# A change to a kernel

A Trainium2 kernel in Tile. Each change is traced through the code before it is run; then its result is given, and at the end why.

## The inputs

From the reference program:

~~~python
D_MODEL = 1024
BATCH = 1
SEQ = 512
DEPTH = 1
GM_WIDTH = D_MODEL // 2
GM_GROUPS = 8
GM_CHUNK = 128
DIL_PAIRS = ((128, 1), (512, 4), (2048, 16))
N_DIL = len(DIL_PAIRS)
HEADS_PER_GROUP = 8
HEAD_DIM = 64
ATT_WIDTH = HEADS_PER_GROUP * HEAD_DIM
N_ATT_HEADS = N_DIL * HEADS_PER_GROUP
ATT_BLOCK = 128
NEG_INF = -1e30
REL_BUCKETS = 32
REL_MAX_EXACT = 16
REL_MAX_DIST = 2048
N_EXPERTS = 32
TOP_K = 4
D_EXPERT = D_MODEL
SWIGLU_LIMIT = 7.0
SWIGLU_ALPHA = 1.702
MOE_BLOCK = 128
DN_ALPHA = (2 * DEPTH) ** 0.25
DN_BETA = (8 * DEPTH) ** -0.25
LN_EPS = 1e-5
UV_COLS = 2 * GM_WIDTH
QKV_COLS = N_DIL * 3 * ATT_WIDTH
GATE_COLS = 2 * D_MODEL
IN_COLS = UV_COLS + QKV_COLS + GATE_COLS
_first_inputs = first_inputs
_narrow_inputs = first_inputs
GRID_W = 64
CTX_LEN = 256
M_HEADS = 4
M_DH = 128
M_W = M_HEADS * M_DH
M_CHUNK = 128
CONV_W = 3
N_GATES = 4 * M_HEADS
A_HEADS = 8
A_KV = 2
A_REP = A_HEADS // A_KV
A_DH = 64
A_W = A_HEADS * A_DH
A_KVW = A_KV * A_DH
Q_BLOCK = 128
def setup_inputs(seed=0):
    out = dict(first_inputs(seed))
    for name, value in second_inputs(seed + 1).items():
        if name != "x":
            out[name + "_2"] = value
    return out
def setup_inputs(seed=0):
    import zlib
    import numpy as np
    out = dict(_drawn_inputs(seed))
    spreads = {}
    factors = {'conv_b_2': 64.0, 'mh_norm_w_2': 3.776}
    for name, (base, spread) in spreads.items():
        noise = np.random.default_rng([zlib.crc32(name.encode()), seed]).standard_normal(out[name].shape)
        drawn = base * np.exp(spread * noise) if base else spread * noise
        out[name] = __import__('jax').numpy.asarray(drawn.astype(out[name].dtype))
    for name, factor in factors.items():
        out[name] = (out[name] * factor).astype(out[name].dtype)
    return out
~~~

## The kernel

This version passes the check below. Parts that the changes do not touch are left out, as marked.

~~~python
import numpy as np
from contextlib import ExitStack
import concourse.bass as bass
import concourse.tile as tile
from concourse import mybir
F32 = mybir.dt.float32
F32R = mybir.dt.float32r
BF = mybir.dt.bfloat16
I32 = mybir.dt.int32
U32 = mybir.dt.uint32
AF = mybir.ActivationFunctionType
OP = mybir.AluOpType
AX = mybir.AxisListType
PSUM = bass.MemoryType.PSUM
DRAM = bass.MemoryType.DRAM
T = 512
D = 1024
NB = 4
# ... lines 19 to 25 left out
def rsqrt(E, v, n, iters=4, np_=128):
# ... lines 27 to 40 left out
def ln_stats(E, srcs, eps=1e-5, np_=128):
# ... lines 42 to 45 left out
        st = p.tile([128, len(pieces), 6], F32, tag=f"ln_st{len(pieces)}", name="ln_st", bufs=3)[0:np_]
# ... lines 47 to 51 left out
    return mv, rsqrt(E, v, n, np_=np_)
def split(E, hi, lo, src, lo_eng=None, hi_eng=None):
    (hi_eng or E.nc.scalar.copy)(hi, src)
    (lo_eng or E.nc.vector).tensor_tensor(lo, src, hi, OP.subtract)
def row_bcast(E, pool, col, name, add=0.0):
# ... lines 57 to 62 left out
        ps = E.ps.tile([128, 512], F32, tag="ps", name="ps")
# ... lines 64 to 72 left out
        raw = E.wraw.tile([128, 2, D], F32, tag="wraw", name="graw")
        raw2 = E.wraw.tile([128, 2, D], F32, tag="wraw", name="graw2")
# ... lines 75 to 81 left out
def load_split(E, src, lo_eng=None):
    nc = E.nc
    raw = E.wraw.tile([128, 2048], F32, tag="wraw", name="wraw")
    nc.sync.dma_start(raw, src)
    hi = E.whi.tile([128, 2048], F32R, tag="whi", name="whi")
    lo = E.whi.tile([128, 2048], F32R, tag="wlo", name="wlo")
    split(E, hi, lo, raw, lo_eng)
    return hi, lo
def mm3(E, ps, a, b, start, stop):
    mm = E.nc.tensor.matmul
    mm(ps, a[0], b[0], start=start, stop=False)
    mm(ps, a[0], b[1], start=False, stop=False)
    mm(ps, a[1], b[0], start=False, stop=stop)
def gemm_A(E, pieces, xh, xl, evac, kt=8):
    w = 2048 // kt
    for c, src in enumerate(pieces):
        hi, lo = load_split(E, src)
        hi = hi.rearrange("p (k n) -> p k n", k=kt)
        lo = lo.rearrange("p (k n) -> p k n", k=kt)
        for t in range(w // 128):
            ps = E.ps.tile([128, 512], F32, tag="ps", name="psA")
# ... lines 103 to 106 left out
def gemm_B(E, pieces, lhs, evac, kt=8, nb=NB):
    per = kt // 4
    for c in range(len(pieces) // per):
        pss = [E.ps.tile([128, 512], F32, tag="ps", name="psB") for _ in range(nb)]
        for q in range(per):
            hi, lo = load_split(E, pieces[c * per + q])
            hi = hi.rearrange("p (k n) -> p k n", k=4)
            lo = lo.rearrange("p (k n) -> p k n", k=4)
# ... lines 115 to 120 left out
def block1(E, a, x1_out):
    nc, tc = E.nc, E.tc
    with ExitStack() as ctx:
        ent = ctx.enter_context
        E.wraw = ent(tc.tile_pool(name="wraw", bufs=3))
        E.whi = ent(tc.tile_pool(name="whi", bufs=2))
        E.work = ent(tc.tile_pool(name="work1", bufs=2))
        ps = E.ps = ent(tc.tile_pool(name="ps1", bufs=8, space=PSUM))
        keep = ent(tc.tile_pool(name="keep1", bufs=1))
        dr = ent(tc.tile_pool(name="dr1", bufs=1, space=DRAM))
# ... lines 131 to 148 left out
            p = ps.tile([128, T], F32, tag="ps", name="pt")
            for b in range(NB):
                nc.tensor.transpose(p[:, b * 128:(b + 1) * 128], x[:, b, j * 128:(j + 1) * 128], E.ident)
            f = work.tile([128, T], F32, tag="hf", name="hf")
# ... lines 153 to 167 left out
        for hf in range(2):
            src = a["gm_b_s"]
# ... lines 170 to 173 left out
        gemm_B(E, [win[i] for i in range(0, 2)], lambda k, b: (hh[:, k, b * 128:b * 128 + 128], hl[:, k, b * 128:b * 128 + 128]), ev_v)
# ... lines 175 to 177 left out
        gemm_A(E, [win[i] for i in range(2, 4)], hh, hl, ev_u)
# ... lines 179 to 187 left out
        gemm_A(E, [win[i] for i in range(4, 8)], hh, hl, ev_ga)
# ... lines 189 to 191 left out
            p = ps.tile([128, NB, 128], F32, tag="ps", name="psg")
# ... lines 193 to 197 left out
            s = work.tile([128, NB, 128], F32, tag="hf", name="sg")
# ... lines 199 to 216 left out
        for g in range(3):
            kw = 256 if g == 0 else 128
            W = kw + 128
# ... lines 220 to 222 left out
            p = ps.tile([128, 512], F32, tag="ps", name="psb")
            nc.tensor.matmul(p[0:8, 0:256], rb[:, g * 8:g * 8 + 8], oh[:, g, :], start=True, stop=True)
            nd, top, st = ((129, 255, 1), (128, 127, 1), (32, 127, 4))[g]
# ... lines 226 to 228 left out
            src = bass.AP(scr.tensor, scr.offset + 127, [[W - 1, 128], [128 * W, 8], [1, kw]])
# ... lines 230 to 235 left out
        for g in range(3):
            base = 8 + 6 * g
# ... lines 238 to 246 left out
            def lhs(k, b):
# ... lines 248 to 253 left out
            for hp in range(4):
                po = ps.tile([128, 512], F32, tag="ps", name="po")
                for i in range(2):
                    h = 2 * hp + i
                    r = slice(64 * i, 64 * i + 64)
                    for u0, nu, nk in batches:
                        kw = nk * 128
                        S = ps.tile([128, nu, kw], F32, tag="ps", name="S")
                        for ui in range(nu):
                            u = u0 + ui
                            k0 = u * 128 + 128 - kw
# ... lines 265 to 268 left out
                        L = work.tile([128, nu, kw], F32, tag="L", name="L")
# ... lines 270 to 276 left out
                        pt = ps.tile([128, nu, nk, 128], F32, tag="ps", name="pt")
# ... lines 278 to 280 left out
                        PT = work.tile([128, nu, nk, 128], F32, tag="PT", name="PT")
# ... lines 282 to 290 left out
        late = tc.alloc_tile_pool(name="late1", bufs=1)
# ... lines 292 to 295 left out
                p = ps.tile([8, T], F32, tag="ps", name="pst")
# ... lines 297 to 315 left out
        bl = late.tile([128, 4, T], F32R, name="bl")
        for hp in range(4):
            for g in range(3):
                p = ps.tile([128, T], F32, tag="ps", name="pw")
# ... lines 320 to 323 left out
            split(E, bh[:, hp, :], bl[:, hp, :], OT[0][:, hp, :])
        gts = {}
        def ev_gb(t, p):
            gts[t] = late.tile([128, T], F32, tag="gt", name="gt", bufs=4)
            nc.scalar.activation(gts[t], p, AF.Sigmoid)
        def ev_b(t, p):
            gt = gts.pop(t)
            nc.vector.tensor_tensor(gt, gt, p, OP.mult)
            nc.gpsimd.tensor_tensor(mg[:, t, :], mg[:, t, :], gt, OP.add)
        for i in range(4):
            gemm_A(E, [win[26 + i]], hh, hl, lambda t, p: ev_gb(2 * i + t, p))
            if i % 2:
                gemm_A(E, [a["wbb"][i // 2]], bh, bl, lambda t, p: ev_b(4 * (i // 2) + t, p), kt=4)
        gemv(E, a["wada"], scb, mod, 16, 32, bada)
        late.release()
        apool.release()
        hpool.release()
        fin = ent(tc.tile_pool(name="fin1", bufs=1))
        mh = fin.tile([128, 8, T], F32R, name="mh")
        ml = fin.tile([128, 8, T], F32R, name="ml")
        for j in range(8):
            split(E, mh[:, j, :], ml[:, j, :], mg[:, j, :])
        E.work = fin
# ... lines 347 to 353 left out
        def ev_o(c, b, p):
            s = slice(c * 512, c * 512 + 512)
            t = work.tile([128, 512], F32, tag="hf", name="t")
            nc.vector.tensor_tensor(t, p, g1b[:, s], OP.mult)
            nc.vector.scalar_tensor_tensor(xr[:, b, s], xr[:, b, s], ALPHA, t, op0=OP.mult, op1=OP.add)
# ... lines 359 to 379 stand in the diff
        sh2b = row_bcast(E, pre, mod[:, 24:32], "sh2b")
        z = pre.tile([128, D], F32, name="z")
        nc.gpsimd.memset(z, 0.0)
        for b in range(NB):
            nc.scalar.dma_start(yd[b * 128:(b + 1) * 128, :], z)
        h2 = pre.tile([128, NB, D], F32, name="h2")
        h2T = pre.tile([128, 8, T], F32, name="h2T")
        wr = pre.tile([128, 8, 32], F32, name="wr")
        nc.scalar.dma_start(wr, a["wrouter"])
# ... lines 389 to 394 stand in the diff
            for hf in range(2):
                nc.scalar.dma_start(braw[32 * hf:32 * hf + 32, :], a["bexp"][:, m, :])
            nc.scalar.copy(btmp, braw)
            nc.vector.tensor_copy(ball[0:32, m, :], btmp[0:32, :])
# ... lines 399 to 404 stand in the diff
                for j in range(4):
                    nc.tensor.transpose(p[:, j, :], h2[:, b, (j4 * 4 + j) * 128:(j4 * 4 + j + 1) * 128], E.ident)
                nc.scalar.copy(h2T[:, j4 * 4:j4 * 4 + 4, b * 128:b * 128 + 128], p)
        A = pre.tile([128, NB, 64], F32, name="A")
        W = pre.tile([128, NB, 32], F32, name="W")
        for b in range(NB):
            p = ps.tile([128, 32], F32, tag="ps", name="pl")
# ... lines 412 to 423 left out
            nc.vector.tensor_scalar(e4, m8[:, 0:4], m8[:, 0:1], None, op0=OP.subtract)
            nc.scalar.activation(e4, e4, AF.Exp)
            nc.vector.tensor_reduce(s1[:, 0:1], e4, axis=AX.X, op=OP.add)
# ... lines 427 to 429 left out
            nc.vector.tensor_tensor(oh, E.iota[:, None, 0:32].to_broadcast([128, 4, 32]),
                                    f8[:, 0:4, None].to_broadcast([128, 4, 32]), OP.is_equal)
            nc.vector.tensor_reduce(A[:, b, 0:32], oh.rearrange("p j e -> p e j"), axis=AX.X, op=OP.add)
            nc.vector.tensor_copy(A[:, b, 32:64], A[:, b, 0:32])
            nc.vector.tensor_tensor(oh, oh, e4[:, :, None].to_broadcast([128, 4, 32]), OP.mult)
            nc.vector.tensor_reduce(W[:, b, :], oh.rearrange("p j e -> p e j"), axis=AX.X, op=OP.add)
# ... lines 436 to 442 stand in the diff
        p = ps.tile([128, 512], F32, tag="ps", name="pc2")
        for b in range(NB):
            nc.tensor.matmul(p[0:64, 0:1], A[:, b, :], E.ones[:, 0:1], start=(b == 0), stop=(b == NB - 1))
        nc.vector.tensor_copy(cs[:, 0:1], p[0:64, 0:1])
        nc.vector.scalar_tensor_tensor(cs[:, 1:2], cs[:, 0:1], 32.0, E.pidx32[0:64, :], op0=OP.mult, op1=OP.subtract)
# ... lines 448 to 454 stand in the diff
        p = ps.tile([128, 512], F32, tag="ps", name="po")
        nc.tensor.matmul(p[0:1, 0:32], E.pidx32[0:32, :], perm[0:32, :], start=True, stop=True)
        order = rt.tile([1, 32], I32, name="order")
        nc.vector.tensor_copy(order, p[0:1, 0:32])
        AT = pre.tile([32, 2, T], F32, name="AT")
        for i, src in enumerate((A, W)):
            p = ps.tile([32, T], F32, tag="ps", name="pat")
            for b in range(NB):
                nc.tensor.transpose(p[:, b * 128:b * 128 + 128], src[:, b, 0:32], E.ident)
            nc.vector.tensor_copy(AT[:, i, :], p)
        Ar = pre.tile([128, NB, 32], F32, name="Ar")
        Wr = rt.tile([128, NB, 32], F32, name="Wr")
        for i, dst in enumerate((Ar, Wr)):
            p = ps.tile([128, NB, 32], F32, tag="ps", name="par")
            for b in range(NB):
                nc.tensor.matmul(p[:, b, :], AT[:, i, b * 128:b * 128 + 128], perm[0:32, :], start=True, stop=True)
            nc.vector.tensor_copy(dst, p)
        posm = rt.tile([128, NB, 32], F32, name="posm")
        p = ps.tile([128, NB, 32], F32, tag="ps", name="pp")
        for b in range(NB):
            for c in range(b + 1):
                nc.tensor.matmul(p[:, b, :], E.triu1 if c == b else E.ones, Ar[:, c, :], start=(c == 0), stop=(c == b))
# ... lines 477 to 560 stand in the diff
            nc.sync.dma_start(pos, ovt[bass.DynSlice(it, 1)].rearrange("o p c -> p (o c)"))
            bc = wk.tile([64, 1], F32, tag="obc", name="obc", bufs=1)
            nc.sync.dma_start(bc, ovb[bass.DynSlice(it, 1)].rearrange("o p -> p o"))
            bcr = wk.tile([64, 1], F32R, tag="obcr", name="obcr", bufs=1)
            nc.vector.tensor_copy(bcr, bc)
# ... lines 566 to 574 stand in the diff
        lng = fin.tile([128, D], F32, name="lng2")
        lnb = fin.tile([128, D], F32, name="lnb2")
        nc.scalar.dma_start(lng, bcast_row(a["ln2_g"], D))
        nc.scalar.dma_start(lnb, bcast_row(a["ln2_b"], D))
# ... lines 579 to 610 stand in the diff
            k = 4 * hf + j
# ... lines 612 to 666 stand in the diff
    nc.scalar.dma_start(s2, bcast_row(a["c_2"], D))
    nc.scalar.activation(s2, s2, AF.Silu)
    sx = pool.tile([128, D], F32, name="sx2")
    nc.scalar.dma_start(sx, bcast_row(a["c_ctx_2"], D))
    nc.scalar.activation(sx, sx, AF.Silu)
    bm = pool.tile([128, 48], F32, name="bm2")
    nc.scalar.dma_start(bm, a["bmod2"])
    for c in range(12):
        raws = [E.wraw.tile([128, 2, D], F32, tag="wraw", name="graw") for _ in range(2)]
        for h in range(2):
            nc.sync.dma_start(raws[h], a["wmod2"][c, :, 2 * h:2 * h + 2, :])
        for i in range(4):
            for vec, dst in ((s2, E.mod2), (sx, E.modc)):
                if dst is E.modc and c >= 4:
# ... lines 681 to 689 left out
def transposed(E, src, nb, hh, hl, mul, add):
    nc = E.nc
    n = nb * 128
    for j in range(8):
        p = E.ps.tile([128, 512], F32, tag="ps", name="ptx")
        for b in range(nb):
            nc.tensor.transpose(p[:, b * 128:(b + 1) * 128], src[:, b, j * 128:(j + 1) * 128], E.ident)
        f = E.work.tile([128, 512], F32, tag="hf", name="hf")
        nc.vector.tensor_scalar(f[:, 0:n], p[:, 0:n], mul[:, j:j + 1], add[:, j:j + 1], op0=OP.mult, op1=OP.add)
        split(E, hh[:, j, :], hl[:, j, :], f[:, 0:n], lo_eng=nc.gpsimd)
def load_split_n(E, src, n):
    nc = E.nc
    raw = E.wraw.tile([128, 2048], F32, tag="wraw", name="wraw")
    nc.sync.dma_start(raw[:, 0:n], src)
    hi = E.whi.tile([128, 2048], F32R, tag="whi", name="whi")
    lo = E.whi.tile([128, 2048], F32R, tag="wlo", name="wlo")
    split(E, hi[:, 0:n], lo[:, 0:n], raw[:, 0:n])
    return hi, lo
def block2(E, a, x1):
    nc, tc = E.nc, E.tc
    with ExitStack() as ctx:
        ent = ctx.enter_context
        ps = E.ps = ent(tc.tile_pool(name="ps3", bufs=8, space=PSUM))
# ... lines 713 to 729 left out
        work = E.work = tc.alloc_tile_pool(name="work3", bufs=2)
        E.wraw = tc.alloc_tile_pool(name="wraw3", bufs=3)
# ... lines 732 to 734 left out
        E.whi = tc.alloc_tile_pool(name="whi3", bufs=2)
# ... lines 736 to 744 left out
        def conv(t, p, n, dst, scale=None):
# ... lines 746 to 752 left out
        def proj_A(pieces, sets):
            for c, src in enumerate(pieces):
                hi, lo = load_split(E, src)
                hi = hi.rearrange("p (k n) -> p k n", k=8)
                lo = lo.rearrange("p (k n) -> p k n", k=8)
                for t in range(2):
                    for xh, xl, n, ev in sets:
                        p = ps.tile([128, 512], F32, tag="ps", name="psA")
# ... lines 761 to 764 left out
        def proj_B(pieces, n, nb, evac):
            pss = [ps.tile([128, 512], F32, tag="ps", name="psB") for _ in range(nb)]
            for q in range(2):
                hi, lo = load_split_n(E, pieces[q], 4 * n)
                hi = hi[:, 0:4 * n].rearrange("p (k n) -> p k n", k=4)
                lo = lo[:, 0:4 * n].rearrange("p (k n) -> p k n", k=4)
# ... lines 771 to 798 left out
        E.work = tc.alloc_tile_pool(name="watt3", bufs=2)
# ... lines 800 to 804 left out
        E.wraw = tc.alloc_tile_pool(name="wraw3b", bufs=2)
        E.whi = tc.alloc_tile_pool(name="whi3b", bufs=2)
# ... lines 807 to 809 left out
            p = ps.tile([128, 512], F32, tag="ps", name="pm")
# ... lines 811 to 814 left out
        E.work = fin
# ... lines 816 to 831 left out
def mlstm(E, a, pool, qT, kT, v1, so, gt, hs):
    nc, ps, work = E.nc, E.ps, E.work
    L = 768
    GI = pool.tile([4, 2, L], F32, name="GI")
    GF = pool.tile([4, 2, L], F32, name="GF")
# ... lines 837 to 839 left out
            p = ps.tile([4, 512], F32, tag="ps", name="pg")
# ... lines 841 to 843 left out
    X = pool.tile([4, 2, L], F32, name="X")
    nc.vector.scalar_tensor_tensor(X, GF, -1.0, GF, op0=OP.mult, op1=OP.max)
    nc.scalar.activation(X, X, AF.Exp, scale=-1.0)
    nc.scalar.activation(X, X, AF.Ln, bias=1.0)
    nc.vector.scalar_tensor_tensor(GF, GF, 0.0, X, op0=OP.min, op1=OP.subtract)
# ... lines 849 to 855 left out
    al = pool.tile([4, 2, 6], F32, name="al")
# ... lines 857 to 859 left out
    for i in range(6):
        for d in range(2):
            c = steps[d][i] * 128
            lo, hi = c, c + 128
# ... lines 864 to 873 left out
    nc.scalar.activation(Bc, Bc, AF.Exp, scale=-1.0)
    WI = pool.tile([4, 2, 512], F32, name="WI")
    Wr = GF
# ... lines 877 to 890 left out
    p = ps.tile([128, 48], F32, tag="ps", name="pdc")
# ... lines 892 to 895 left out
    for qi, src in enumerate((GI, WI, Bc, Wr)):
        p = ps.tile([128, 2, 6, 4], F32, tag="ps", name="pcl")
# ... lines 898 to 910 left out
        p = ps.tile([128, 4, 128], F32, tag="ps", name="pkn")
# ... lines 912 to 916 left out
        p = ps.tile([128, 4, 128], F32, tag="ps", name="pS")
# ... lines 918 to 926 left out
                p = ps.tile([128, 4, 128], F32, tag="ps", name="pA")
# ... lines 928 to 936 left out
                    p1 = ps.tile([128, 2, 129], F32, tag="ps", name="p1")
                    p2 = ps.tile([128, 2, 129], F32, tag="ps", name="p2")
# ... lines 939 to 960 left out
                    p = ps.tile([128, 2, 129], F32, tag="ps", name="pU")
# ... lines 962 to 994 left out
    t = work.tile([128, 8, 2, 16], F32, tag="rt", name="rt")
# ... lines 996 to 1002 left out
    t2 = work.tile([128, 8, 2, 16], F32, tag="rt", name="rt2")
# ... lines 1004 to 1007 left out
    nc, ps, work = E.nc, E.ps, E.work
# ... lines 1009 to 1016 left out
    pk = [ps.tile([128, 512], F32, tag="ps", name="pk") for _ in range(2)]
# ... lines 1018 to 1029 left out
        p = ps.tile([128, 4, 128], F32, tag="ps", name="pq")
# ... lines 1031 to 1034 left out
        po = ps.tile([128, 512], F32, tag="ps", name="po")
# ... lines 1036 to 1038 left out
                s1 = ps.tile([128, 512], F32, tag="ps", name="s1")
                s2 = ps.tile([128, 512], F32, tag="ps", name="s2")
# ... lines 1041 to 1055 left out
                    pt = ps.tile([128, 4, 128], F32, tag="ps", name="pt")
# ... lines 1057 to 1091 left out
    pf = tk.tile([128, nh, 16], BF, tag="pf", name="pf")
# ... lines 1093 to 1117 left out
    nc.vector.tensor_reduce(gs, g, axis=AX.X, op=OP.add)
    nc.vector.reciprocal(gs, gs)
    nc.vector.tensor_tensor(g, g, gs[:, :, None].to_broadcast([128, nh, 16]), OP.mult)
def peer(E, a, x1, out):
    nc, tc = E.nc, E.tc
    mod = E.mod2
    with ExitStack() as ctx:
        ent = ctx.enter_context
        dr = ent(tc.tile_pool(name="dr4", bufs=1, space=DRAM))
        keep = ent(tc.tile_pool(name="keep4", bufs=1))
        ps = E.ps = tc.alloc_tile_pool(name="ps4", bufs=8, space=PSUM)
# ... lines 1129 to 1132 left out
        E.offs, E.iota16 = offb[:, 0:2], offb[:, 2:3]
# ... lines 1134 to 1140 left out
        xd = dr.tile([T, D], F32, name="xd")
        tk = ent(tc.tile_pool(name="tk4", bufs=1))
        e12 = tk.tile([128, NB, 2, 8, 16], F32, name="e12")
        gw = tk.tile([128, NB, 8, 16], F32, name="gw")
        pre = tc.alloc_tile_pool(name="pre4", bufs=1, side="right")
        E.work = pre
        E.wraw = tc.alloc_tile_pool(name="wraw4", bufs=2, side="right")
        E.whi = tc.alloc_tile_pool(name="whi4", bufs=2, side="right")
# ... lines 1149 to 1151 left out
        ix = pre.tile([128, NB, 16, 16], U32, name="ix")
        order = (2, 3, 1, 0)
# ... lines 1154 to 1156 left out
            p = ps.tile([128, 512], F32, tag="ps", name="ptx")
# ... lines 1158 to 1169 left out
                p = ps.tile([128, 512], F32, tag="ps", name="psA")
# ... lines 1171 to 1175 left out
                p = ps.tile([128, NB, 128], F32, tag="ps", name="psc")
# ... lines 1177 to 1264 left out
            p = ps.tile([128, 4, 128], F32, tag="ps", name="pT")
# ... lines 1266 to 1272 left out
                    p = ps.tile([128, 4, 128], F32, tag="ps", name="pG")
# ... lines 1274 to 1288 left out
        ps = E.ps = ent(tc.tile_pool(name="ps5", bufs=2, space=PSUM))
        psy = ent(tc.tile_pool(name="psy4", bufs=1, space=PSUM))
        dn = tc.alloc_tile_pool(name="dn4", bufs=2, side="right")
        E.wraw = tc.alloc_tile_pool(name="wraw5", bufs=3, side="right")
        E.whi = tc.alloc_tile_pool(name="whi5", bufs=3, side="right")
        Gv = G.rearrange("t a c -> t (a c)")
        y = [[psy.tile([128, 512], F32, name=f"y{b}{n}") for n in range(2)] for b in range(3)]
        NC = 32
# ... lines 1297 to 1300 left out
        def v_part(c, cT, n, b):
            if b == 0:
                vw[n] = load_split5(E, a["pv"][c, n], 2 + n)
            hi, lo = vw[n]
            for i in range(4):
                st, sp = c == 0 and i == 0, c == NC - 1 and i == 3
# ... lines 1307 to 1311 left out
        def s_part(c, w, b):
            pS = ps.tile([128, 512], F32, tag="ps", name="pS")
            for k in range(8):
                hi, lo = w[k // 4][0][:, k % 4, :], w[k // 4][1][:, k % 4, :]
# ... lines 1316 to 1333 left out
            p = ps.tile([128, 4, m], F32, tag="ps", name="pc")
# ... lines 1335 to 1378 left out
def load_split5(E, src, i):
    nc = E.nc
    raw = E.wraw.tile([128, 2048], F32, tag="wraw", name="wraw")
    nc.sync.dma_start(raw, src)
    hi = E.whi.tile([128, 2048], F32R, tag="whi", name="whi")
    lo = E.whi.tile([128, 2048], F32R, tag="wlo", name="wlo")
    split(E, hi, lo, raw, lo_eng=nc.vector if i == 0 else nc.gpsimd)
    return hi.rearrange("p (k n) -> p k n", k=4), lo.rearrange("p (k n) -> p k n", k=4)
def ln_apply(E, out, src, g, b, np_=128):
# ... lines 1388 to 1397 left out
def constants():
# ... lines 1399 to 1406 left out
    s4 = np.zeros((4, 4, 128), np.float32)
# ... lines 1408 to 1419 left out
    pos = np.stack([t // 64, t % 64], 2).astype(np.float32)
# ... lines 1421 to 1450 left out
def prep(inp):
# ... lines 1452 to 1479 left out
    for hf in range(2):
        for q in range(2):
            for c, w in ((4 * hf + q, wg), (4 * hf + 2 + q, wu), (8 + 2 * hf + q, wd)):
                we[:, c] = w[:, q, :, :, hf, :].transpose(0, 2, 1, 3)
    o["wexp"] = we.reshape(32, 12, 128, 2048)
# ... lines 1485 to 1504 left out
    o["pu"] = np.stack(piece_B(f["peer_u_2"][0].T, 0, 16384)).reshape(32, 2, 128, 2048)
# ... lines 1506 to 1512 left out
def setup(E, ctx, a):
    nc, tc = E.nc, E.tc
    ent = ctx.enter_context
    E.const = ent(tc.tile_pool(name="const", bufs=1))
    E.small = ent(tc.tile_pool(name="small", bufs=2))
    E.ident = E.const.tile([128, 128], F32, name="ident")
    nc.scalar.dma_start(E.ident, a["c_ident"])
    E.ones = E.const.tile([128, 128], F32, name="ones")
    nc.gpsimd.memset(E.ones, 1.0)
    E.magic = E.const.tile([128, 1], I32, name="magic")
    nc.gpsimd.memset(E.magic, 0x5f3759e0)
    for n, sh in (("triu1", [128, 128]), ("iota", [128, 512]), ("pidx32", [128, 1]), ("caps", [32, 1]),
                  ("tokid", [128, NB, 2])):
        load_const(E, a, E.const, n, sh)
# ... lines 1527 to 1542 stand in the diff
    arrs = prep(inputs)
    nc = _bacc.Bacc("TRN2", target_bir_lowering=False, num_devices=1)
    aps = {}
# ... lines 1546 to 1555 left out
~~~

## The check

Each version is built for the chip and then run in the instruction-level simulator with its race detector on. The run must end, and the outputs must be finite and agree with the reference within bounds. A version can fail by a data race, a semaphore race, a deadlock, NaN or inf, wrong values, a read of memory that it has not written, or a refusal by the build. The simulator fills memory that was never written with NaN and refuses most reads of bytes that still belong to an earlier tile. Tile gives a tile its slot at its first write; tiles of one tag take their slots in the order in which the code first writes them, while other ready work may be reordered; a deadlock over slots is found when the kernel is built. The race detector takes semaphore waits and drains, with what follows from them, as order. Queue order serves between TensorE's matmuls and transposes, except in the row-tile case below; on another engine it does not order a compute instruction's write after an earlier compute instruction's read, whatever the distance. It also counts as data races, when nothing orders them, two engines on one PSUM bank and 32-partition quadrant, reads included; two matmuls from different row tiles of one tiling mode into one bank and quadrant; and two Pool instructions in which different Q7 cores both read or both write the same 16 partitions, the cores being counted from each operand's start partition. A wait on an engine's compute instruction covers its earlier compute instructions. Most reads of SBUF or PSUM bytes last written under another tensor's name are refused, padding included.

## Change 1, to the kernel above

~~~diff
--- before.py
+++ after.py
@@ -359,21 +359,22 @@
         gemm_B(E, [a["wout"][i] for i in range(4)], lambda k, b: (mh[:, k, b * 128:b * 128 + 128], ml[:, k, b * 128:b * 128 + 128]), ev_o)
         for b in range(NB):
             ln_apply(E, x1_out[:, b, :], xr[:, b, :], lng, lnb)
-CAPS = [384, 256, 256] + [128] * 29
+CAPS = [384, 192, 192] + [128] * 9 + [64] * 20
 NOV = 64
 def moe(E, a, x1):
     nc, tc = E.nc, E.tc
     mod = E.mod
     with ExitStack() as ctx:
         ent = ctx.enter_context
-        ps = E.ps = ent(tc.tile_pool(name="ps2", bufs=6, space=PSUM))
+        ps = E.ps = ent(tc.tile_pool(name="ps2", bufs=4, space=PSUM))
         pt = ent(tc.tile_pool(name="pt2", bufs=2, space=PSUM))
         dr = ent(tc.tile_pool(name="dr2", bufs=1, space=DRAM))
         rt = ent(tc.tile_pool(name="rt2", bufs=1))
         E.wraw = ent(tc.tile_pool(name="wraw2", bufs=4))
-        E.whi = ent(tc.tile_pool(name="whi2", bufs=3))
+        E.whi = ent(tc.tile_pool(name="whi2", bufs=4))
         h2d = dr.tile([T, D], F32, name="h2d")
         yd = dr.tile([T, D], F32, name="yd")
+        xd = dr.tile([T, D], F32, name="xd2")
         pre = tc.alloc_tile_pool(name="pre2", bufs=1)
         E.work = pre
         sc2b = row_bcast(E, pre, mod[:, 32:40], "sc2b", add=1.0)
@@ -389,6 +390,8 @@
         br = pre.tile([128, 32], F32, name="br")
         nc.scalar.dma_start(br, bcast_row(a["b_router"], 32))
         ball = rt.tile([64, 3, D], F32R, name="ball")
+        fold = rt.tile([128, 64], F32, name="fold")
+        nc.vector.tensor_tensor(fold, E.ident[:, 0:64], E.ident[:, 64:128], OP.add)
         for m in range(3):
             braw = pre.tile([64, D], F32, tag="braw", name="braw", bufs=2)
             btmp = pre.tile([64, D], F32R, tag="btmp", name="btmp", bufs=2)
@@ -399,6 +402,7 @@
             nc.vector.tensor_tensor(ball[32:64, m, :], braw[32:64, :], btmp[32:64, :], OP.subtract)
         for b in range(NB):
             ln_apply(E, h2[:, b, :], x1[:, b, :], sc2b, sh2b)
+            nc.scalar.dma_start(xd[b * 128:(b + 1) * 128, :], x1[:, b, :])
             nc.scalar.dma_start(h2d[b * 128:(b + 1) * 128, :], h2[:, b, :])
             for j4 in range(2):
                 p = ps.tile([128, 4, 128], F32, tag="ps", name="p")
@@ -436,7 +440,7 @@
         p = ps.tile([128, 512], F32, tag="ps", name="pc")
         for b in range(NB):
             nc.tensor.matmul(p[0:64, 0:32], E.ones[:, 0:64], A[:, b, 0:32], start=(b == 0), stop=(b == NB - 1))
-        cs = pre.tile([64, 8], F32, name="cs")
+        cs = rt.tile([64, 8], F32, name="cs")
         key = pre.tile([64, 32], F32, name="key")
         nc.vector.tensor_scalar(key, p[0:64, 0:32], 32.0, None, op0=OP.mult)
         nc.vector.tensor_tensor(key, key, E.iota[0:64, 0:32], OP.subtract)
@@ -448,7 +452,7 @@
         gt = pre.tile([64, 32], F32, name="gt")
         nc.vector.tensor_scalar(gt, key, cs[:, 1:2], None, op0=OP.is_gt)
         nc.vector.tensor_reduce(cs[:, 2:3], gt, axis=AX.X, op=OP.add)
-        perm = pre.tile([64, 32], F32, name="perm")
+        perm = rt.tile([64, 32], F32, name="perm")
         nc.vector.tensor_scalar(perm, E.iota[0:64, 0:32], cs[:, 2:3], None, op0=OP.is_equal)
         permr = rt.tile([64, 32], F32R, name="permr")
         nc.vector.tensor_copy(permr, perm)
@@ -477,84 +481,95 @@
         nc.vector.scalar_tensor_tensor(posm.rearrange("p a b -> p (a b)"), p.rearrange("p a b -> p (a b)"), 1.0,
                                        Ar.rearrange("p a b -> p (a b)"), op0=OP.add, op1=OP.mult)
         nc.vector.tensor_scalar(posm, posm, -1.0, None, op0=OP.add)
-        p = ps.tile([128, 512], F32, tag="ps", name="pn")
-        nc.tensor.matmul(p[0:32, 0:1], perm[0:32, :], cs[0:32, 0:1], start=True, stop=True)
-        oc = pre.tile([32, 8], F32, name="oc")
-        nc.vector.tensor_tensor(oc[:, 0:1], p[0:32, 0:1], E.caps, OP.subtract)
-        o4 = pre.tile([32, 4], F32, name="o4")
-        nc.vector.tensor_tensor(o4, oc[:, 0:1].to_broadcast([32, 4]), E.iota[0:32, 0:512:128], OP.is_gt)
-        nc.vector.tensor_reduce(oc[:, 1:2], o4, axis=AX.X, op=OP.add)
-        p = ps.tile([128, 512], F32, tag="ps", name="pn2")
-        nc.tensor.matmul(p[0:32, 0:1], E.triu1[0:32, 0:32], oc[:, 1:2], start=True, stop=True)
-        nc.vector.tensor_copy(oc[:, 2:3], p[0:32, 0:1])
-        nc.vector.tensor_tensor(oc[:, 3:4], oc[:, 2:3], oc[:, 1:2], OP.add)
-        p = ps.tile([128, 512], F32, tag="ps", name="pn3")
-        nc.tensor.matmul(p[0:1, 0:1], E.ones[0:32, 0:1], oc[:, 1:2], start=True, stop=True)
-        nov = rt.tile([1, 1], I32, name="nov")
-        nc.vector.tensor_copy(nov, p[0:1, 0:1])
-        osel = pre.tile([32, NOV], F32, name="osel")
-        otmp = pre.tile([32, NOV], F32, name="otmp")
-        nc.vector.tensor_scalar(osel, E.iota[0:32, 0:NOV], oc[:, 2:3], None, op0=OP.is_ge)
-        nc.vector.tensor_scalar(otmp, E.iota[0:32, 0:NOV], oc[:, 3:4], None, op0=OP.is_lt)
-        nc.vector.tensor_tensor(osel, osel, otmp, OP.mult)
-        nc.vector.tensor_scalar(otmp, E.iota[0:32, 0:NOV], oc[:, 2:3], 128.0, op0=OP.subtract, op1=OP.mult)
-        nc.vector.tensor_scalar(otmp, otmp, E.caps, -1.0, op0=OP.add, op1=OP.mult)
-        nc.vector.tensor_tensor(otmp, otmp, osel, OP.mult)
-        PT = pre.tile([32, 2, T], F32, name="PT")
-        for i, src in enumerate((posm, Wr)):
-            p = ps.tile([32, T], F32, tag="ps", name="ppt")
-            for b in range(NB):
-                nc.tensor.transpose(p[:, b * 128:b * 128 + 128], src[:, b, :], E.ident)
-            nc.vector.tensor_copy(PT[:, i, :], p)
-        ovt = dr.tile([NOV, 128, 8], F32, name="ovt")
-        ovs = pre.tile([128, NOV, 8], F32, name="ovs")
-        for i in range(2):
-            for b in range(NB):
-                p = ps.tile([128, NOV], F32, tag="ps", name="pov")
-                nc.tensor.matmul(p, PT[:, i, b * 128:b * 128 + 128], osel, start=True, stop=(i == 1))
-                if i == 0:
-                    nc.tensor.matmul(p, E.ones[0:32, :], otmp, start=False, stop=True)
-                nc.vector.tensor_copy(ovs[:, :, 4 * i + b], p)
-        nc.scalar.dma_start(ovt.rearrange("n p c -> p n c"), ovs)
-        p = ps.tile([64, 128], F32, tag="ps", name="ppm")
-        nc.tensor.transpose(p[0:32, 0:64], perm, E.ident[0:64, 0:64])
-        permT = pre.tile([32, 64], F32, name="permT")
-        nc.vector.tensor_copy(permT, p[0:32, 0:64])
-        p = ps.tile([64, 512], F32, tag="ps", name="pbs")
-        nc.tensor.matmul(p[:, 0:NOV], permT, osel, start=True, stop=True)
-        bsel = pre.tile([64, NOV], F32, name="bsel")
-        nc.vector.tensor_copy(bsel, p[:, 0:NOV])
-        ovb = dr.tile([NOV, 64], F32, name="ovb")
-        nc.scalar.dma_start(ovb.rearrange("n p -> p n"), bsel)
-        p = ps.tile([64, 512], F32, tag="ps", name="pbe")
-        nc.tensor.matmul(p[0:1, 0:NOV], E.pidx32[0:32, :], bsel[0:32, :], start=True, stop=True)
-        oe = pre.tile([1, NOV], I32, name="oe")
-        nc.vector.tensor_copy(oe, p[0:1, 0:NOV])
-        ove = dr.tile([NOV, 1], I32, name="ove")
-        nc.scalar.dma_start(ove.rearrange("n o -> o n"), oe)
         pre.release()
+        E.xpool.release()
         wk = tc.alloc_tile_pool(name="wk2", bufs=2)
         E.work = wk
         env = Env()
-        env.__dict__.update(ps=ps, pt=pt, wk=wk, h2d=h2d, yd=yd, ball=ball)
-        front = {}
-        blocks = [(r, j) for r in range(32) for j in range(CAPS[r] // 128)]
-        def do_front(i):
-            r, j = blocks[i]
-            front[i] = moe_front(E, env, posm[:, :, r], Wr[:, :, r], 128 * j)
-        for i in range(2):
-            do_front(i)
-        nxt = 2
-        i = 0
-        for r in range(32):
-            n = CAPS[r] // 128
-            while nxt < min(i + n + 1, len(blocks)):
-                do_front(nxt)
-                nxt += 1
-            rv = nc.sync.value_load(order[0:1, r:r + 1], min_val=0, max_val=31)
-            moe_expert(E, env, lambda c: a["wexp"][bass.DynSlice(rv, 1), c].rearrange("o p n -> p (o n)"),
-                       [front.pop(i + q) for q in range(n)], permr[:, r:r + 1])
-            i += n
+        env.__dict__.update(ps=ps, pt=pt, wk=wk, h2d=h2d, yd=yd, ball=ball, fold=fold, piece=0)
+        ovt = dr.tile([NOV, 128, 8], F32, name="ovt")
+        ovb = dr.tile([NOV, 64], F32, name="ovb")
+        ove = dr.tile([NOV, 1], I32, name="ove")
+        nov = rt.tile([1, 1], I32, name="nov")
+        def overflow():
+            p = pt.tile([128, 512], F32, tag="pt", name="pn")
+            nc.tensor.matmul(p[0:32, 0:1], perm[0:32, :], cs[0:32, 0:1], start=True, stop=True)
+            oc = rt.tile([32, 8], F32, name="oc")
+            nc.vector.tensor_tensor(oc[:, 0:1], p[0:32, 0:1], E.caps, OP.subtract)
+            o4 = rt.tile([32, 4], F32, name="o4")
+            nc.vector.tensor_tensor(o4, oc[:, 0:1].to_broadcast([32, 4]), E.iota[0:32, 0:512:128], OP.is_gt)
+            nc.vector.tensor_reduce(oc[:, 1:2], o4, axis=AX.X, op=OP.add)
+            p = pt.tile([128, 512], F32, tag="pt", name="pn2")
+            nc.tensor.matmul(p[0:32, 0:1], E.triu1[0:32, 0:32], oc[:, 1:2], start=True, stop=True)
+            nc.vector.tensor_copy(oc[:, 2:3], p[0:32, 0:1])
+            nc.vector.tensor_tensor(oc[:, 3:4], oc[:, 2:3], oc[:, 1:2], OP.add)
+            p = pt.tile([128, 512], F32, tag="pt", name="pn3")
+            nc.tensor.matmul(p[0:1, 0:1], E.ones[0:32, 0:1], oc[:, 1:2], start=True, stop=True)
+            nc.vector.tensor_copy(nov, p[0:1, 0:1])
+            osel = rt.tile([32, NOV], F32, name="osel")
+            otmp = rt.tile([32, NOV], F32, name="otmp")
+            nc.vector.tensor_scalar(osel, E.iota[0:32, 0:NOV], oc[:, 2:3], None, op0=OP.is_ge)
+            nc.vector.tensor_scalar(otmp, E.iota[0:32, 0:NOV], oc[:, 3:4], None, op0=OP.is_lt)
+            nc.vector.tensor_tensor(osel, osel, otmp, OP.mult)
+            nc.vector.tensor_scalar(otmp, E.iota[0:32, 0:NOV], oc[:, 2:3], 128.0, op0=OP.subtract, op1=OP.mult)
+            nc.vector.tensor_scalar(otmp, otmp, E.caps, -1.0, op0=OP.add, op1=OP.mult)
+            nc.vector.tensor_tensor(otmp, otmp, osel, OP.mult)
+            PT = wk.tile([128, D], F32, tag="xg", name="PT")[0:32].rearrange("p (a b) -> p a b", a=2)
+            for i, src in enumerate((posm, Wr)):
+                p = pt.tile([32, T], F32, tag="pt", name="ppt")
+                for b in range(NB):
+                    nc.tensor.transpose(p[:, b * 128:b * 128 + 128], src[:, b, :], E.ident)
+                nc.vector.tensor_copy(PT[:, i, :], p)
+            ovs = wk.tile([128, D], F32, tag="xg", name="ovs")[:, 0:8 * NOV].rearrange("p (n c) -> p n c", c=8)
+            for i in range(2):
+                for b in range(NB):
+                    p = pt.tile([128, NOV], F32, tag="pt", name="pov")
+                    nc.tensor.matmul(p, PT[:, i, b * 128:b * 128 + 128], osel, start=True, stop=(i == 1))
+                    if i == 0:
+                        nc.tensor.matmul(p, E.ones[0:32, :], otmp, start=False, stop=True)
+                    nc.vector.tensor_copy(ovs[:, :, 4 * i + b], p)
+            nc.scalar.dma_start(ovt.rearrange("n p c -> p n c"), ovs)
+            p = pt.tile([64, 128], F32, tag="pt", name="ppm")
+            nc.tensor.transpose(p[0:32, 0:64], perm, E.ident[0:64, 0:64])
+            permT = rt.tile([32, 64], F32, name="permT")
+            nc.vector.tensor_copy(permT, p[0:32, 0:64])
+            p = pt.tile([64, 512], F32, tag="pt", name="pbs")
+            nc.tensor.matmul(p[:, 0:NOV], permT, osel, start=True, stop=True)
+            bsel = rt.tile([64, NOV], F32, name="bsel")
+            nc.vector.tensor_copy(bsel, p[:, 0:NOV])
+            nc.scalar.dma_start(ovb.rearrange("n p -> p n"), bsel)
+            p = pt.tile([64, 512], F32, tag="pt", name="pbe")
+            nc.tensor.matmul(p[0:1, 0:NOV], E.pidx32[0:32, :], bsel[0:32, :], start=True, stop=True)
+            oe = rt.tile([1, NOV], I32, name="oe")
+            nc.vector.tensor_copy(oe, p[0:1, 0:NOV])
+            nc.scalar.dma_start(ove.rearrange("n o -> o n"), oe)
+        def blocks(cap):
+            return [(i, min(128, cap - i)) for i in range(0, cap, 128)]
+        def stream(st, ranks, ahead):
+            fronts = lambda r: [moe_front(E, env, st, posm[:, :, r], Wr[:, :, r], i, n) for i, n in blocks(CAPS[r])]
+            fr = fronts(ranks[0])
+            for j, r in enumerate(ranks):
+                rv = nc.sync.value_load(order[0:1, r:r + 1], min_val=0, max_val=31)
+                nxt = None
+                for q, _ in enumerate(moe_expert(E, env, st, lambda c: a["wexp"][bass.DynSlice(rv, 1), c].rearrange("o p (k n) -> p (o k) n", k=4),
+                                                 fr, permr[:, r:r + 1])):
+                    if q == ahead and j + 1 < len(ranks):
+                        nxt = fronts(ranks[j + 1])
+                    yield
+                fr = nxt
+        nbig = sum(c > 64 for c in CAPS)
+        big, small = stream("", range(nbig), 8), stream("s", range(nbig, 32), 5)
+        per = [5] * 12 + [2] * 24 + [1.22] * 1000
+        owed = 0.0
+        for k, _ in enumerate(big):
+            owed += per[k]
+            while owed >= 1:
+                next(small, None)
+                owed -= 1
+            if k == 12:
+                overflow()
+        for _ in small:
+            pass
         nv = nc.values_load(nov[0:1, 0:1], min_val=0, max_val=NOV)
         with tc.For_i(0, nv, 1) as it:
             pos = wk.tile([128, 8], F32, tag="opos", name="opos", bufs=1)
@@ -566,9 +581,12 @@
             oe1 = wk.tile([1, 1], I32, tag="oe1", name="oe1", bufs=1)
             nc.sync.dma_start(oe1, ove[bass.DynSlice(it, 1)])
             rv = nc.sync.value_load(oe1[0:1, 0:1], min_val=0, max_val=31)
-            f = moe_front(E, env, pos[:, 0:4], pos[:, 4:8], 0)
-            moe_expert(E, env, lambda c: a["wexp"][bass.DynSlice(rv, 1), c].rearrange("o p n -> p (o n)"), [f], bcr)
+            f = moe_front(E, env, "", pos[:, 0:4], pos[:, 4:8], 0)
+            for _ in moe_expert(E, env, "", lambda c: a["wexp"][bass.DynSlice(rv, 1), c].rearrange("o p (k n) -> p (o k) n", k=4),
+                                [f], bcr):
+                pass
         wk.release()
+        x1 = new_x1(E)
         fin = tc.alloc_tile_pool(name="fin2", bufs=1)
         E.work = fin
         g2b = row_bcast(E, fin, mod[:, 40:48], "g2b")
@@ -579,32 +597,42 @@
         for b in range(NB):
             y = fin.tile([128, D], F32, tag="y", name="y", bufs=2)
             nc.scalar.dma_start(y, yd[b * 128:(b + 1) * 128, :])
+            nc.sync.dma_start(x1[:, b, :], xd[b * 128:(b + 1) * 128, :])
             nc.vector.tensor_tensor(y, y, g2b, OP.mult)
             nc.vector.scalar_tensor_tensor(y, x1[:, b, :], ALPHA, y, op0=OP.mult, op1=OP.add)
             ln_apply(E, x1[:, b, :], y, lng, lnb)
         fin.release()
-def moe_front(E, env, pos, w, base):
+    return x1
+def moe_front(E, env, st, pos, w, base, n=128):
     nc, wk = E.nc, env.wk
     sel = wk.tile([128, NB, 128], F32, tag="sel", name="sel", bufs=1)
-    nc.vector.tensor_tensor(sel, E.iota[:, None, base:base + 128].to_broadcast([128, NB, 128]),
-                            pos[:, :, None].to_broadcast([128, NB, 128]), OP.is_equal)
+    for i in range(128 // n):
+        nc.vector.tensor_tensor(sel[:, :, i * n:i * n + n], E.iota[:, None, base:base + n].to_broadcast([128, NB, n]),
+                                pos[:, :, None].to_broadcast([128, NB, n]), OP.is_equal)
     p = env.pt.tile([128, 8], F32, tag="pt", name="pm")
     for b in range(NB):
         nc.tensor.matmul(p[:, 0:2], sel[:, b, :], E.tokid[:, b, :], start=(b == 0), stop=(b == NB - 1))
     for b in range(NB):
         nc.tensor.matmul(p[:, 2:3], sel[:, b, :], w[:, b:b + 1], start=(b == 0), stop=(b == NB - 1))
-    m = wk.tile([128, 4], F32, tag="m", name="m", bufs=4)
+    m = wk.tile([128, 4], F32, tag="m" + st, name="m", bufs=4)
     nc.vector.tensor_copy(m[:, 0:3], p[:, 0:3])
-    ix = wk.tile([128, 2], I32, tag="ix", name="ix", bufs=4)
+    ix = wk.tile([128, 2], I32, tag="ix" + st, name="ix", bufs=4)
     nc.vector.tensor_copy(ix[:, 0:1], m[:, 0:1])
     nc.vector.scalar_tensor_tensor(ix[:, 1:2], m[:, 1:2], -4096.0, m[:, 0:1], op0=OP.mult, op1=OP.add)
-    sx = wk.tile([128, 1], I32, tag="sx", name="sx", bufs=4)
+    sx = wk.tile([128, 1], I32, tag="sx" + st, name="sx", bufs=4)
     nc.vector.tensor_scalar(sx, ix[:, 1:2], 4096.0, None, op0=OP.add)
-    xg = wk.tile([128, D], F32, tag="xg", name="xg", bufs=2)
-    nc.gpsimd.indirect_dma_start(out=xg, out_offset=None, in_=env.h2d,
-                                 in_offset=bass.IndirectOffsetOnAxis(ap=ix[:, 0:1], axis=0))
-    xh = wk.tile([128, 8, 128], F32R, tag="xh", name="xh", bufs=4)
-    xl = wk.tile([128, 8, 128], F32R, tag="xl", name="xl", bufs=4)
+    xg = wk.tile([128, D], F32, tag="xg", name="xg")
+    nc.gpsimd.indirect_dma_start(out=xg[0:n], out_offset=None, in_=env.h2d,
+                                 in_offset=bass.IndirectOffsetOnAxis(ap=ix[0:n, 0:1], axis=0))
+    if n == 64:
+        xp = wk.tile([128, 8, 2, 64], F32R, tag="xp" + st, name="xp", bufs=2 if st else 1)
+        q = env.pt.tile([128, 8, 64], F32, tag="pt", name="px")
+        for k in range(8):
+            nc.tensor.transpose(q[:, k, :], xg[0:64, k * 128:k * 128 + 128], E.ident[0:64, 0:64])
+        split(E, xp[:, :, 0, :], xp[:, :, 1, :], q)
+        return xp, None, sx, m
+    xh = wk.tile([128, 8, 128], F32R, tag="xh", name="xh", bufs=3)
+    xl = wk.tile([128, 8, 128], F32R, tag="xl", name="xl", bufs=3)
     for hf in range(2):
         q = env.pt.tile([128, 4, 128], F32, tag="pt", name="px")
         for j in range(4):
@@ -612,55 +640,102 @@
             nc.tensor.transpose(q[:, j, :], xg[:, k * 128:k * 128 + 128], E.ident)
         split(E, xh[:, 4 * hf:4 * hf + 4, :], xl[:, 4 * hf:4 * hf + 4, :], q)
     return xh, xl, sx, m
-def moe_expert(E, env, src, fr, bsel):
+def moe_expert(E, env, st, src, fr, bsel):
     nc, wk, ps = E.nc, env.wk, env.ps
     n = len(fr)
     bl = bsel.to_broadcast([64, 128])
-    def product(lhs, c, m, hf):
-        out = [ps.tile([128, 512], F32, tag="ps", name="pe") for _ in range(n)]
+    packed = [f[1] is None for f in fr]
+    def product(lhs, c, m, hf, out):
         for i in range(n):
-            nc.tensor.matmul(out[i], bl, env.ball[:, m, hf * 512:hf * 512 + 512], start=True, stop=False)
+            out.append(ps.tile([128, 512], F32, tag="ps" + st, name="pe", bufs=2 if st else 4))
+        def half(i, hi, lo, k0):
+            for k2 in range(2):
+                k = k0 + k2
+                if packed[i]:
+                    l = lhs[i][0][:, k].rearrange("p a b -> p (a b)")
+                    nc.tensor.matmul(out[i], l, hi[:, k2, :], start=(k == 0), stop=False)
+                    nc.tensor.matmul(out[i], l, lo[:, k2, :], start=False, stop=(k == 7))
+                else:
+                    mm3(E, out[i], (lhs[i][0][:, k, :], lhs[i][1][:, k, :]), (hi[:, k2, :], lo[:, k2, :]), k == 0, k == 7)
+                if k == 0:
+                    r = 64 if packed[i] else 128
+                    nc.tensor.matmul(out[i][0:r], bl[:, 0:r], env.ball[:, m, hf * 512:hf * 512 + 512],
+                                     start=False, stop=False)
         for q in range(2):
-            hi, lo = load_split(E, src(c + q))
-            hi = hi.rearrange("p (k n) -> p k n", k=4)
-            lo = lo.rearrange("p (k n) -> p k n", k=4)
-            for i in range(n):
-                for k4 in range(4):
-                    k = 4 * q + k4
-                    mm3(E, out[i], (lhs[i][0][:, k, :], lhs[i][1][:, k, :]), (hi[:, k4, :], lo[:, k4, :]),
-                        False, k == 7)
-        return out
+            raw = E.wraw.tile([128, 4, 512], F32, tag="wraw", name="wraw")
+            nc.sync.dma_start(raw, src(c + q))
+            for h2 in range(2):
+                hi = E.whi.tile([128, 2, 512], F32R, tag="whi", name="whi")
+                lo = E.whi.tile([128, 2, 512], F32R, tag="wlo", name="wlo")
+                env.piece += 1
+                split(E, hi, lo, raw[:, 2 * h2:2 * h2 + 2, :], nc.gpsimd if env.piece % 3 == 0 else None)
+                for i in range(n):
+                    half(i, hi, lo, 4 * q + 2 * h2)
+            if q == 0:
+                yield
+    def folded(p):
+        raw = wk.tile([128, 512], F32, tag="raw", name="raw")
+        nc.scalar.copy(raw, p)
+        q = env.pt.tile([128, 4, 64], F32, tag="pt", name="pf")
+        for j in range(4):
+            nc.tensor.matmul(q[:, j, :], raw[:, j * 128:j * 128 + 128], env.fold, start=True, stop=True)
+        return q.rearrange("p a b -> p (a b)")
     acts = []
     for i in range(n):
-        acts.append((wk.tile([128, 8, 128], F32R, tag="ah", name="ah", bufs=3),
-                     wk.tile([128, 8, 128], F32R, tag="al", name="al", bufs=3)))
+        if packed[i]:
+            acts.append((wk.tile([128, 8, 2, 64], F32R, tag="ap" + st, name="ap", bufs=1),))
+        else:
+            acts.append((wk.tile([128, 8, 128], F32R, tag="ah", name="ah", bufs=3),
+                         wk.tile([128, 8, 128], F32R, tag="al", name="al", bufs=3)))
     for hf in range(2):
-        pg = product(fr, 4 * hf, 0, hf)
+        pg = []
+        yield from product(fr, 4 * hf, 0, hf, pg)
         gs = []
         for i in range(n):
-            g = wk.tile([128, 512], F32, tag="g", name="g", bufs=3)
-            nc.vector.tensor_scalar(g, pg[i], 7.0, None, op0=OP.min)
+            w = 256 if packed[i] else 512
+            g = wk.tile([128, w], F32, tag=f"g{w}" + st, name="g", bufs=3 if w == 512 else 1)
+            nc.vector.tensor_scalar(g, folded(pg[i]) if packed[i] else pg[i], 7.0, None, op0=OP.min)
             s = wk.tile([128, 512], F32, tag="s", name="s", bufs=1)
-            nc.scalar.activation(s, g, AF.Sigmoid, scale=1.702)
-            nc.gpsimd.tensor_tensor(g, g, s, OP.mult)
+            nc.scalar.activation(s[:, 0:w], g, AF.Sigmoid, scale=1.702)
+            nc.gpsimd.tensor_tensor(g, g, s[:, 0:w], OP.mult)
             gs.append(g)
-        pu = product(fr, 4 * hf + 2, 1, hf)
+        yield
+        pu = []
+        yield from product(fr, 4 * hf + 2, 1, hf, pu)
         for i in range(n):
-            u = wk.tile([128, 512], F32, tag="u", name="u", bufs=2)
-            nc.vector.tensor_scalar(u, pu[i], 7.0, -7.0, op0=OP.min, op1=OP.max)
+            w = 256 if packed[i] else 512
+            u = wk.tile([128, 512], F32, tag="u", name="u", bufs=2)[:, 0:w]
+            nc.vector.tensor_scalar(u, folded(pu[i]) if packed[i] else pu[i], 7.0, -7.0, op0=OP.min, op1=OP.max)
             nc.vector.scalar_tensor_tensor(u, u, 1.0, gs[i], op0=OP.add, op1=OP.mult)
-            q = env.pt.tile([128, 4, 128], F32, tag="pt", name="pa")
-            for j in range(4):
-                nc.tensor.transpose(q[:, j, :], u[:, j * 128:j * 128 + 128], E.ident)
-            split(E, acts[i][0][:, 4 * hf:4 * hf + 4, :], acts[i][1][:, 4 * hf:4 * hf + 4, :], q)
-    ys = [wk.tile([128, D], F32, tag="ys", name="ys", bufs=3) for _ in range(n)]
+            s4 = slice(4 * hf, 4 * hf + 4)
+            if packed[i]:
+                split(E, acts[i][0][:, s4, 0, :], acts[i][0][:, s4, 1, :], u.rearrange("p (a b) -> p a b", a=4))
+            else:
+                q = env.pt.tile([128, 4, 128], F32, tag="pt", name="pa")
+                for j in range(4):
+                    nc.tensor.transpose(q[:, j, :], u[:, j * 128:j * 128 + 128], E.ident)
+                split(E, acts[i][0][:, s4, :], acts[i][1][:, s4, :], q)
+        yield
+    ys = [wk.tile([128, D], F32, tag="ys" + st, name="ys", bufs=2 if st else 3) for _ in range(n)]
     for hf in range(2):
-        pd = product(acts, 8 + 2 * hf, 2, hf)
+        pd = []
+        yield from product(acts, 8 + 2 * hf, 2, hf, pd)
         for i in range(n):
-            nc.scalar.activation(ys[i][:, hf * 512:hf * 512 + 512], pd[i], AF.Copy, scale=fr[i][3][:, 2:3])
+            s = slice(hf * 512, hf * 512 + 512)
+            wt = fr[i][3]
+            if packed[i]:
+                t = wk.tile([64, 512], F32, tag="t", name="t", bufs=1)
+                nc.scalar.activation(t, pd[i][64:128], AF.Copy, scale=wt[64:128, 2:3])
+                nc.vector.scalar_tensor_tensor(ys[i][0:64, s], pd[i][0:64], wt[0:64, 2:3], t, op0=OP.mult, op1=OP.add)
+            else:
+                nc.scalar.activation(ys[i][:, s], pd[i], AF.Copy, scale=wt[:, 2:3])
+        if hf == 0:
+            yield
     for i in range(n):
-        nc.gpsimd.indirect_dma_start(out=env.yd, out_offset=bass.IndirectOffsetOnAxis(ap=fr[i][2][:, 0:1], axis=0),
-                                     in_=ys[i], in_offset=None, bounds_check=T - 1, oob_is_err=False, compute_op=OP.add)
+        r = 64 if packed[i] else 128
+        nc.gpsimd.indirect_dma_start(out=env.yd, out_offset=bass.IndirectOffsetOnAxis(ap=fr[i][2][0:r, 0:1], axis=0),
+                                     in_=ys[i][0:r], in_offset=None, bounds_check=T - 1, oob_is_err=False, compute_op=OP.add)
+    yield
 def mod2_gemv(E, a, pool):
     nc = E.nc
     s2 = pool.tile([128, D], F32, name="s2")
@@ -1527,16 +1602,20 @@
     E.mod = E.const.tile([128, 48], F32, name="mod")
     E.mod2 = E.const.tile([128, 48], F32, name="mod2")
     E.modc = E.const.tile([128, 16], F32, name="modc")
+def new_x1(E):
+    E.xpool = E.tc.alloc_tile_pool(name="x1p", bufs=1, side="right")
+    return E.xpool.tile([128, NB, D], F32, name="x1")
 def body(tc, a, out):
     with ExitStack() as ctx:
         E = Env()
         E.nc, E.tc = tc.nc, tc
         setup(E, ctx, a)
-        x1 = E.const.tile([128, NB, D], F32, name="x1")
+        x1 = new_x1(E)
         block1(E, a, x1)
-        moe(E, a, x1)
+        x1 = moe(E, a, x1)
         block2(E, a, x1)
         peer(E, a, x1, out)
+        E.xpool.release()
 def kernel(**inputs):
     import concourse.bacc as _bacc
     from concourse.bass_utils import run_bass_kernel_spmd as _run
~~~

### Trace

1. The hunks, in order.
- `CAPS` becomes 384, 192, 192, nine of 128, twenty of 64. `ps2` bufs go from 6 to 4, `whi2` from 3 to 4, and a DRAM tile `xd` appears.
- `fold` [128,64] sums two halves of `E.ident`. x1 is saved to `xd`. `cs` and `perm` move to `rt`.
- The overflow tables move into `overflow()`, with PSUM in tag `pt` and staging in `xg`. `pre` and the x1 pool are released early.
- Two generators, `big` (stream "") and `small` (stream "s"), are interleaved by `per`.
- The tail reloads x1 from `xd` into a new tile.
- `moe_front` gains `n` and `st`, and a packed path `xp`. Tags `m`, `ix`, `sx` carry `st` with bufs=4; `xh`/`xl` drop from 4 to 3.
- `moe_expert` becomes a generator with half-piece `whi`/`wlo` tiles [128,2,512], `folded`, and PSUM tag "ps"+st.
- `new_x1` allocates x1 on the right side; `body` uses it.

2. Counts. 3+9+20 = 32 ranks and `nbig` = 12. `blocks(192)` gives (0,128),(128,64); `blocks(384)` gives three of 128. PSUM tags are `ps` 4, `pss` 2 and `pt` 2, which makes eight banks. The packed px tile, 8·64 fp32, is 2 KiB, one bank.

3. Is the packed arithmetic right? `sel` is filled twice for n=64, so rows 64..127 of `m` repeat rows 0..63. The stationary operand is (hi|lo), so output rows r and r+64 are added by `fold`, or at the end by `t`. The bias goes to `out[i][0:r]`, r=64, so it is counted once. It is issued after the k=0 matmul with start=True, which itself writes the whole bank in all four quadrants, so it accumulates. The bias has K=64 at partition 0 while the others have K=128, so no second row tile of one mode appears. `t` is read and written at partitions 0:64; `wt[64:128]` matches `pd[i][64:128]`. These close.

4. Yields of `moe_expert`. Each hf of gate/up gives four: mid-gate, after gate, mid-up, after up. Those are q=0..7. Down hf=0 gives 8 (mid) and 9 (end), down hf=1 gives 10 (mid), and the final yield is 11. `stream` builds the next rank's fronts when `q == ahead`: 8 for big, 5 for small.

5. Do `xh`/`xl` with bufs=3 hold? At q=8 rank 0's three xh tiles have had their last reads (up hf=1, before yield 7). Rank 1 needs one xh and one `xp`. This closes.

6. Does `m` with bufs=4 hold? Rank 0 makes m0, m1, m2. At q=8 rank 1's fronts make m3 (128 rows) and m4 (64 rows). m0 is still live, because `nc.scalar.activation(ys[i][:, s], pd[i], AF.Copy, scale=wt[:, 2:3])` reads it for hf=1, emitted between yields 10 and 11. So five tiles are live in four slots, and m4's first write `nc.vector.tensor_copy(m[:, 0:3], p[:, 0:3])` must wait for that activation. `sx` likewise has five live until rank 0's scatter. In the old loop `nxt < min(i + n + 1, ...)` gave 3+1 = 4, exactly the slots. A later release alone is not a cycle, since other ready work may go ahead; the question is whether rank 0's down hf=1 needs something queued behind m4.

7. What is stuck behind m4? Rank 1's second front has `pm` in one `pt` slot, read by the m4 copy. Its next `pt` tile is px, written from `xg[0:64]`, which comes from the gather by `ix`, which comes from m4. First writes in a tag follow code order, so every later `pt` tile waits for that px.

8. What comes next in code? The fronts were emitted before big's yield 8 (k=8). `per[8]` is 5, and k=0..7 took 40 small steps, so steps 40..44 follow. Step 40 is small expert 3 (steps 36..47), q=4.
- Step 41 (q=5) ends gate hf=1 and calls `folded(pg[i])`: `raw` is copied, so the `pss` slot frees, but `pf` is a `pt` tile and is blocked by step 7. `g` therefore is not written.
- Step 43 (q=7) does the same for up; it takes the second `raw` slot. So `acts` chunks k=4..7 (hf=1) cannot be written.
- Step 44 (q=8) uses chunks k=0..3 of `ap`, written at hf=0, and can run.

9. Does big get through anyway? Its step to yield 9 (down hf=0, second half) takes a `wraw` and two `whi`/`wlo` pairs and can run. Then k=9 gives steps 45..49.
- Step 45 (q=9): down hf=0, k=4..7, needs the blocked chunks. Two `whi` slots stay held.
- Step 46 (q=10): down hf=1, k=0..3; its `pss` slot is free after the `raw` copies, so it can run and release.
- Step 47 (q=11): down hf=1, k=4..7, blocked. Two more `whi` held; all four slots are now full.
- Steps 48 and 49 begin small expert 4 and want four more `whi` tiles; none can be first-written.

Big's code to yield 10, down hf=1 of rank 0, asks for `whi` tiles after those of steps 48 and 49. In tag order it cannot get them.

10. The cycle is closed: m4 waits for the release of m0; m0 waits for rank 0's down hf=1 activation; that waits for `whi` slots; those wait for small expert 3's down matmuls on k=4..7; those wait for `pf`; `pf` stands after px in tag `pt`; px waits for m4. Small's own `m` has tag "ms", so it offers no extra slot to m4. Reordering other ready work cannot break it, since every edge is a data dependence, a slot release, or a tag's order of first writes.

11. Remaining places, briefly. `overflow()` at k=12 follows the stuck point. `perm` and `cs` in `rt` outlive `pre`. `permT` and `bsel` are written before they are read. `xd` is written for all four b before x1's pool is released, and the reload into the new x1 covers all of it. `E.caps` must follow `CAPS`; the line that fills it is left out. The SBUF total cannot be formed from the printed lines.

12. Weighing: the arithmetic and PSUM placement hold. The slot cycle from five live `m` tiles in four slots is met on every schedule and is found at build time. The forecast is a deadlock.

Verdict before the run: it deadlocks (chance of passing: 5 in 100).

### Result

The version deadlocked.

~~~text
DeadlockException: Deadlock detected!
Tile m_6242 (needed by I-6243, InstTensorCopy from kernel.py::618) is waiting for a slot of tag 'm' (without tag= or offset=, a tile's tag is its name) of pool 'wk2' (bufs=4); all of that tag's slots are held by m_4399, m_4437, m_4475, m_6203.
Tile sel_6747 (needed by I-6748, InstTensorTensor from kernel.py::610) is waiting for a slot of tag 'sel' (without tag= or offset=, a tile's tag is its name) of pool 'wk2' (bufs=1); all of that tag's slots are held by sel_6315.
Tile whi_6548 (needed by I-6550, InstTensorCopy from kernel.py::54) is waiting for a slot of tag 'whi' (without tag= or offset=, a tile's tag is its name) of pool 'whi2' (bufs=4); all of that tag's slots are held by whi_6472, whi_6480, whi_6513, whi_6521.
Tile wraw_6667 (needed by I-6668, InstDMACopy from kernel.py::666) is waiting for a slot of tag 'wraw' (without tag= or offset=, a tile's tag is its name) of pool 'wraw2' (bufs=4); all of that tag's slots are held by wraw_6546, wraw_6565, wraw_6598, wraw_6648.
If the tiles on a line above must be live at the same time, raise bufs= for their tag or give some of them another tag.
  line 1631, in kernel: with tile.TileContext(nc) as tc:
~~~

## Trying a fix

Step 6 found it: m_6242 is rank 1's second front, held off by m_4399, m_4437, m_4475 (rank 0) and m_6203 (rank 1's first). Three plus two live tiles need five slots. `sx` has the same count until rank 0's scatters, so both tags get bufs=5.

~~~diff
--- before.py
+++ after.py
@@ -615,10 +615,10 @@
     for b in range(NB):
         nc.tensor.matmul(p[:, 2:3], sel[:, b, :], w[:, b:b + 1], start=(b == 0), stop=(b == NB - 1))
-    m = wk.tile([128, 4], F32, tag="m" + st, name="m", bufs=4)
+    m = wk.tile([128, 4], F32, tag="m" + st, name="m", bufs=5)
     nc.vector.tensor_copy(m[:, 0:3], p[:, 0:3])
     ix = wk.tile([128, 2], I32, tag="ix" + st, name="ix", bufs=4)
     nc.vector.tensor_copy(ix[:, 0:1], m[:, 0:1])
     nc.vector.scalar_tensor_tensor(ix[:, 1:2], m[:, 1:2], -4096.0, m[:, 0:1], op0=OP.mult, op1=OP.add)
-    sx = wk.tile([128, 1], I32, tag="sx" + st, name="sx", bufs=4)
+    sx = wk.tile([128, 1], I32, tag="sx" + st, name="sx", bufs=5)
     nc.vector.tensor_scalar(sx, ix[:, 1:2], 4096.0, None, op0=OP.add)
     xg = wk.tile([128, D], F32, tag="xg", name="xg")
~~~

With five slots the second front of rank 1 no longer waits for rank 0's down projection. Later ranks need at most 2 + 2 tiles, and in code order the other printed tags of `wk2`, `whi2`, `wraw2` and PSUM fit their counts. The extra slots are small, but the SBUF total rests on left-out lines. A race or a wrong value that the deadlock hid may still appear. A pass is likelier than not. Chance of passing: 80 in 100.

The patched version passed the check.

The run confirms that five slots for `m` let the build order the program, and the checked outputs agree; the patched version was not run on a chip. The patch cures the fault for the check and gives up no overlap and no part of the change, only a little SBUF. It does not show that `sx` needed its fifth slot, since both lines ran together. The printed lines show no other place to mend.

## Why change 1 failed

A tile takes its slot at its first write and gives it up after its last read, so with more tiles still to be read in code order, the new one included, than slots in its tag, the new tile waits for a read that stands later in the code. That is a deadlock only if this read in turn waits for something behind the new tile. The old loop made one front past the current expert, which kept four tiles at most. Emitting all of the next rank's fronts at q=8 exceeded that, and the tags `pt` and `whi`, shared by both streams, closed the ring.

On a chip. The build stops while the instructions are being ordered, so no program exists and nothing reaches a chip.

The trace in hindsight. The forecast of a deadlock was right. Step 6 decided it by its count, and steps 7 to 10 gave the ring; the held `whi` tiles fit steps 45 and 47. Two of the message's lines went unmentioned: at small q=5 the next small front is emitted as well, which fits the `sel` line, and the four `wraw` tiles stay held because their pieces cannot be split without a `whi` slot. `sx` also has five live tiles, but only the scatter reads them, so a wait there appears to close no ring; no run tried it alone. Step 11's remark on `E.caps` rests on a left-out line, and the same step left the SBUF total open. The patched version passing settles that total, and `E.caps` only as far as the check's inputs reach.

To carry over. When a change moves a later expert's fronts ahead of the current one's end, count per tag the tiles live together at the point of emission, with the largest block counts, against `bufs=`. If there are too many, check whether the read that must free the slot waits, through data, a slot or a tag's order of first writes, for anything behind the new tile; tags shared by two streams, in PSUM or in SBUF, are where to look first.
